# A change to a kernel

A Trainium2 kernel in Tile for eight cores. Each change is traced through the code before it is run; then its result is given, and at the end why.

## The inputs

From the reference program:

~~~python
D_MODEL = 2048
BATCH = 1
SEQ = 512
DEPTH = 1
HEAD_DIM = 128
N_HEADS = D_MODEL // HEAD_DIM
N_HEADS_A = N_HEADS // 2
N_HEADS_B = N_HEADS - N_HEADS_A
WIDTH_A = N_HEADS_A * HEAD_DIM
WIDTH_B = N_HEADS_B * HEAD_DIM
DIL_CONFIGS = ((128, 1), (512, 4), (2048, 16))
DIL_BLOCK = 128
NSA_KV_GROUPS = 2
NSA_HPG = N_HEADS_B // NSA_KV_GROUPS
KV_WIDTH_B = NSA_KV_GROUPS * HEAD_DIM
CMP_BLOCK = 32
CMP_STRIDE = 16
CMP_HIDDEN = 2 * HEAD_DIM
SEL_BLOCK = 64
SEL_TOP_N = 16
SEL_FORCED_LOCAL = 2
SEL_Q_CHUNK = 64
FORCE_BONUS = 1.0e3
WIN_SIZE = 512
WIN_BLOCK = 128
N_GATES = 3
FFN_HIDDEN = -(-(8 * D_MODEL) // (3 * 256)) * 256
RMS_EPS = 1e-6
NEG_INF = -1e30
COL_SIZES = (WIDTH_A, WIDTH_A, WIDTH_A,
             WIDTH_B,
             KV_WIDTH_B, KV_WIDTH_B,
             KV_WIDTH_B, KV_WIDTH_B,
             KV_WIDTH_B, KV_WIDTH_B,
             N_HEADS_B * N_GATES)
P_IN = sum(COL_SIZES)
kernel_name = "hybrid_dilated_nsa_swiglu_block"
def setup_float32(seed: int = 0) -> dict:
    key = jax.random.key(0)
    ks = jax.random.split(key, 20)
    f32 = jnp.float32
    nrm = lambda k, shape, fan_in: jax.random.normal(k, shape, f32) * (fan_in ** -0.5)
    gain = lambda k, shape: 1.0 + 0.02 * jax.random.normal(k, shape, f32)
    return {
        "x": jax.random.normal(ks[0], (BATCH, SEQ, D_MODEL), f32),
        "norm1_g": gain(ks[1], (DEPTH, D_MODEL)),
        "w_in": nrm(ks[2], (DEPTH, D_MODEL, P_IN), D_MODEL),
        "cmp_pe_k": 0.1 * jax.random.normal(ks[3], (DEPTH, CMP_BLOCK, HEAD_DIM), f32),
        "cmp_w1_k": nrm(ks[4], (DEPTH, CMP_BLOCK * HEAD_DIM, CMP_HIDDEN), CMP_BLOCK * HEAD_DIM),
        "cmp_w2_k": nrm(ks[5], (DEPTH, CMP_HIDDEN, HEAD_DIM), CMP_HIDDEN),
        "cmp_pe_v": 0.1 * jax.random.normal(ks[6], (DEPTH, CMP_BLOCK, HEAD_DIM), f32),
        "cmp_w1_v": nrm(ks[7], (DEPTH, CMP_BLOCK * HEAD_DIM, CMP_HIDDEN), CMP_BLOCK * HEAD_DIM),
        "cmp_w2_v": nrm(ks[8], (DEPTH, CMP_HIDDEN, HEAD_DIM), CMP_HIDDEN),
        "grp_norm_a": gain(ks[9], (DEPTH, WIDTH_A)),
        "grp_norm_b": gain(ks[10], (DEPTH, WIDTH_B)),
        "w_out": nrm(ks[11], (DEPTH, WIDTH_A + WIDTH_B, D_MODEL), WIDTH_A + WIDTH_B),
        "norm2_g": gain(ks[12], (DEPTH, D_MODEL)),
        "w_gate": nrm(ks[13], (DEPTH, D_MODEL, FFN_HIDDEN), D_MODEL),
        "w_up": nrm(ks[14], (DEPTH, D_MODEL, FFN_HIDDEN), D_MODEL),
        "w_down": nrm(ks[15], (DEPTH, FFN_HIDDEN, D_MODEL), FFN_HIDDEN),
        "final_g": gain(ks[16], (D_MODEL,)),
    }
def setup_float32(seed=0):
    import zlib
    import numpy as np
    out = dict(_drawn_inputs(seed))
    spreads = {}
    factors = {'norm1_g': 2.71,
     'cmp_pe_k': 8.0,
     'grp_norm_a': 15.389,
     'grp_norm_b': 15.802,
     'norm2_g': 5.2,
     'final_g': 8.433,
     'cmp_pe_v': 3.109}
    for name, (base, spread) in spreads.items():
        noise = np.random.default_rng([zlib.crc32(name.encode()), seed]).standard_normal(out[name].shape)
        drawn = base * np.exp(spread * noise) if base else spread * noise
        out[name] = __import__('jax').numpy.asarray(drawn.astype(out[name].dtype))
    for name, factor in factors.items():
        out[name] = (out[name] * factor).astype(out[name].dtype)
    return out
def setup_inputs():
    return {k: jnp.asarray(v).astype(jnp.bfloat16) for k, v in setup_float32(0).items()}
~~~

## The kernel

This version passes the check below. Parts that the changes do not touch are left out, as marked.

~~~python
import numpy as np
import concourse.bass as bass
from concourse import mybir
from concourse.libnrt import (
    PhysicalAddress,
    get_dma_mask_from_physical,
    logical_to_physical_core_id,
)
BF = mybir.dt.bfloat16
F32 = mybir.dt.float32
ACTF = mybir.ActivationFunctionType
ALU = mybir.AluOpType
AX = mybir.AxisListType
S, D, HD = 512, 2048, 128
FF = 5632
FC = FF // 8
# ... lines 17 to 31 left out
def _tables():
# ... lines 33 to 38 left out
    mult = ((d >= 0) & (d <= 128)).astype(int) + ((d >= 0) & (d % 4 == 0)) + ((d >= 0) & (d % 16 == 0))
    lnm = np.where(mult > 0, np.log(np.maximum(mult, 1)), 0.0)
    t = np.arange(512).reshape(4, 128).T[:, :, None]
# ... lines 42 to 44 left out
    for r in range(8):
        out[r, :, 0:512] = np.where(mult > 0, -sa[r] * d + lnm, NEG)
        out[r, :, 512:1024] = np.where(d >= 0, -sb[r] * d, NEG)
        out[r, :, 1024:] = np.where(rel >= 0, -sb[r] * rel, NEG).reshape(128, 124)
    return out
def _group_plan(node_parity):
    phys_of = [logical_to_physical_core_id(lg, node_parity, trn_type="TRN2") for lg in range(NODE)]
    progs = {}
    for lg, ps in enumerate(phys_of):
        first = lg - lg % 4
        taken, writes = 0, []
        for pd in phys_of[first : first + 4]:
            free = get_dma_mask_from_physical(ps, pd) & ~taken
            mine = [e for e in range(16) if free >> e & 1][:4]
            assert len(mine) == 4
            eng = sum(1 << e for e in mine)
            taken |= eng
            writes.append((pd, eng))
        progs[ps] = (lg % 8, writes)
    return progs
def _group_send(tc, cc, sem, pieces_of_rank):
    plans = {}
    for arm in tc.SwitchCoreId([mybir.EngineType.Pool], n=4 * NODE):
        par = arm.node_id_4 & 1
        if par not in plans:
            plans[par] = _group_plan(par)
        rank, writes = plans[par][arm.pa.phys]
        trs = []
        for pd, eng in writes:
            pa = PhysicalAddress.from_phys(pd)
            pieces = [
                ([src], [bass.Dst(dst, rid=pa.rid, pnc=pa.pnc, write_sem=sem.sem)])
                for src, dst in pieces_of_rank(rank)
            ]
            trs.append(bass.RemoteDMATransfer(dma_engine_mask=eng, pieces=pieces))
        cc.remote_dma_fused(trs)
def kernel(tc, ins, outs):
    nc = tc.nc
    out = outs[0]
    pid = nc.partition_id()
    r4 = pid % 4
    G8 = [list(range(8))]
    v, s, g, te = nc.vector, nc.scalar, nc.gpsimd, nc.tensor
    tabs_d = nc.inline_tensor(_tables(), "biastabs")
    ident_d = nc.inline_tensor(np.eye(128, dtype=np.float32), "ident32")
    bo = np.kron(np.eye(16), np.ones((8, 8))).astype(np.float32)
    sel8_d = nc.inline_tensor(np.tile(np.eye(8, dtype=np.float32), (1, 16)), "sel8")
    blk_d = nc.inline_tensor(bo, "blockones")
    with (
        tc.sbuf_pool(name="cst", bufs=1) as cst,
        tc.sbuf_pool(name="ovl", bufs=1) as ovl,
        tc.sbuf_pool(name="wk", bufs=3) as wk,
        tc.sbuf_pool(name="wp", bufs=8) as wp,
        tc.psum_pool(name="pmm", bufs=2) as pmm,
        tc.psum_pool(name="psc", bufs=2) as psc,
        tc.psum_pool(name="ptp", bufs=2) as ptp,
        tc.psum_pool(name="pac", bufs=2) as pac,
    ):
        T = lambda name, shape, dt=BF: cst.tile(shape, dt, name=name)
        O = lambda name, shape, off, dt=BF: ovl.tile(shape, dt, name=name, offset=off)
        xt = [O(f"xt{i}", [128, D], 40960 + 4096 * i) for i in range(4)]
        ident = T("ident", [128, 128], F32)
        identb = T("identb", [128, 128])
        ones32 = T("ones32", [128, 128], F32)
        vec1, vecs = T("vec1", [16, 128]), T("vecs", [128, 128])
        wd = O("wd", [128, 16, 512], 0)
        wt = O("wt", [128, 16, 196], 16384)
        tabs = T("tabs", [128, 1148], F32)
# ... lines 113 to 119 stand in the diff
        gf8 = O("gf8", [8, 256], 63488)
        sel8 = O("sel8", [8, 128], 64000, F32)
        sel8b = O("sel8b", [8, 128], 64512)
        blk = T("blk", [128, 128], F32)
        x2 = ins["x"][0]
        w_in = ins["w_in"][0].rearrange("(k p) c -> p k c", p=128)
        sy = nc.sync
        flow = []
        def ld(dst, src, depth=3):
            inst = sy.dma_start(out=dst, in_=src)
            if len(flow) >= depth:
                tc.add_manual_dep(
                    inst.ins,
                    flow[-depth].ins.name,
                    mybir.DependencyInfo(mybir.DependencyClass.Sync, mybir.DependencyReason.DATA),
                    reason="bounded prefetch queue",
                )
            flow.append(inst)
        def wcol(dst, off, n):
            ld(dst, w_in[:, :, bass.ds(off, n)])
        ld(xt[0][:], x2[0:128, :])
# ... lines 141 to 147 stand in the diff
        s.dma_start(out=vecs[32:64, :], in_=ins["cmp_pe_k"][0])
        s.dma_start(out=vecs[64:96, :], in_=ins["cmp_pe_v"][0])
        hi3 = (r4 + 1) // 4
        g128 = (pid // 4) * 128
        r2 = r4 // 2
        wcol(wd[:, :, 0:128], r4 * 256 + hi3 * 256 + g128 + 4096, 128)
# ... lines 154 to 179 stand in the diff
        ld(sel8[:], sel8_d[:, :], 2)
        wdv = ins["w_down"][0]
        for j in range(5):
            ld(wdn[:, j, :], wdv[128 * j : 128 * j + 128, :], 2)
        ld(wdn[0:64, 5, :], wdv[640:704, :], 2)
        v.tensor_copy(identb[:], ident[:])
        v.memset(ones32[:], 1.0)
        mhalf = T("mhalf", [128, 8], F32)
        v.memset(mhalf[:], -0.5)
        onesb = T("onesb", [128, 4])
        v.memset(onesb[:], 0.0)
        v.memset(onesb[:, 0:1], 1.0)
        v.memset(onesb[:, 3:4], 1.0)
        vps = ptp.tile([128, 1024], BF, tag="tp")
        te.transpose(vps[:, 0:16], vec1[:], identb[0:16, 0:16])
        g1c = T("g1c", [128, 16], F32)
        v.tensor_copy(g1c[:], vps[:, 0:16])
# ... lines 197 to 211 stand in the diff
                return sems.pop(0)
            def bcast(dst, src, **kw):
                sem = take()
                n = cc.remote_dma_broadcast_einops(dst, src, remote_sem=sem, **kw)
                cc.wait_inc(sem, n, acquire=[dst])
            def rsqrt_cols(dst, src, mul, n):
                tmp = wk.tile([128, 8], F32, tag="rsq")
                v.tensor_scalar(tmp[:, 0:n], src, mul, EPS, op0=ALU.mult, op1=ALU.add)
                g.tensor_tensor(dst, tmp[:, 0:n], mhalf[:, 0:n], op=ALU.pow)
            def bcast_cols(dst, cols, n):
                ps = ptp.tile([128, 512], F32, tag="tp")
                for i in range(n):
                    dg = wk.tile([128, 128], F32, tag="dg32")
                    v.tensor_scalar(dg[:], ident[:], cols[:, i : i + 1], None, op0=ALU.mult)
                    te.matmul(ps[:, 128 * i : 128 * i + 128], ones32[:], dg[:], start=True, stop=True)
                v.tensor_copy(dst, ps[:, 0 : 128 * n])
            xT = O("xT", [128, 16, S], 24576)
            ssq = T("ssq", [128, 4], F32)
            rstd = T("rstd", [128, 4], F32)
            rbc = T("rbc", [128, S], F32)
            junk = O("junk", [128, D], 65536)
            junk2 = T("junk2", [128, 256])
            kvT = T("kvT", [128, S])
            kaT, qaT, qbT = T("kaT", [128, S]), T("qaT", [128, S]), T("qbT", [128, S])
            vA = T("vA", [128, 4, 128])
            vsw = T("vsw", [128, 4, 64])
            gates = T("gates", [128, 4, 3], F32)
            def in_norm(h):
                for i in (2 * h, 2 * h + 1):
                    s.activation(junk[:], xt[i][:], ACTF.Square, accum_out=ssq[:, i : i + 1])
                    for q in range(2):
                        ps = ptp.tile([128, 8, 128], BF, tag="tp")
                        for j in range(8):
                            k = 8 * q + j
                            te.transpose(ps[:, j, :], xt[i][:, 128 * k : 128 * k + 128], identb[:])
                        v.tensor_tensor(
                            xT[:, 8 * q : 8 * q + 8, 128 * i : 128 * i + 128],
                            ps[:],
# ... lines 250 to 255 stand in the diff
                hs = slice(256 * h, 256 * h + 256)
                ps = pmm.tile([128, 512], F32, tag="mm")
                for k in range(16):
                    te.matmul(ps[:, 0:256], wd[:, k, 128 * j : 128 * j + 128], xT[:, k, hs], start=k == 0, stop=k == 15)
                if scl is None:
                    v.tensor_tensor(dst[:, hs], ps[:, 0:256], rbc[:, hs], op=ALU.mult)
                else:
                    v.scalar_tensor_tensor(dst[:, hs], ps[:, 0:256], scl, rbc[:, hs], op0=ALU.mult, op1=ALU.mult)
            def tok(h):
                for i in (2 * h, 2 * h + 1):
                    ps = pmm.tile([128, 512], F32, tag="mm")
                    for k in range(16):
                        te.matmul(ps[:, 0:67], xT[:, k, 128 * i : 128 * i + 128], wt[:, k, 128:195], start=k == 0, stop=k == 15)
                    rc = rstd[:, i : i + 1]
                    s.activation(vsw[:, i, :], ps[:, 0:64], ACTF.Copy, scale=rc)
                    gx = wk.tile([128, 3], F32, tag="gx")
                    v.tensor_scalar(gx[:], ps[:, 64:67], rc, 0.5, op0=ALU.mult, op1=ALU.mult)
                    gt = wk.tile([128, 3], F32, tag="gt")
                    s.activation(gt[:], gx[:], ACTF.Tanh)
                    v.tensor_scalar(gates[:, i, :], gt[:], 0.5, 0.5, op0=ALU.mult, op1=ALU.add)
            def va(h):
                ps = pmm.tile([128, 512], F32, tag="mm")
                for ii in range(2):
                    i = 2 * h + ii
                    for k in range(16):
# ... lines 281 to 349 stand in the diff
                v.tensor_tensor_reduce(sb[:, 0:n], sps, tab, -1.0, 1e20 if floor else 3e38, ALU.add, ALU.min, nm[:])
                pb = wk.tile([128, 512], BF, tag="pb")
                rs = wk.tile([128, 1], F32, tag="rs")
                s.activation(pb[:, 0:n], sb[:, 0:n], ACTF.Exp, bias=nm[:], scale=-1.0, accum_out=rs[:])
                if floor:
                    v.tensor_scalar(rs[:], rs[:], 1e-30, None, op0=ALU.max)
                ri = wk.tile([128, 1], F32, tag="ri")
                v.reciprocal(ri[:], rs[:])
                dg = wk.tile([128, 128], BF, tag="dgb")
                if gate is None:
                    v.tensor_scalar(dg[:], identb[:], ri[:], None, op0=ALU.mult)
# ... lines 361 to 404 stand in the diff
                            mm.append((vt[:, kb, :], ptb[:, 128 * kb : 128 * kb + 128]))
                for j, (l, r) in enumerate(mm):
                    te.matmul(o, l, r, start=j == 0, stop=j == len(mm) - 1)
                kind, i = sts[0][0:2]
                h, a = i // 2, 0 if kind == "A" else 1
                cs = slice(128 * (i % 2), 128 * (i % 2) + 128)
                s.activation(osq[h][a][:, cs], o, ACTF.Square)
                v.tensor_scalar(osend[h][a][:, cs], o, vc[:, 2 + a : 3 + a], None, op0=ALU.mult)
            hres = O("hres", [128, 4, 256], 65536, F32)
            osend = [[O(f"osend{h}{a}", [128, 256], 52224 + 1024 * h + 512 * a) for a in range(2)] for h in range(2)]
            sssend = [[T(f"sssend{h}{a}", [1, 256]) for a in range(2)] for h in range(2)]
            hsend = [O(f"hsend{h}", [128, 2, 256], 54272 + 1024 * h) for h in range(2)]
            s2send = [T(f"s2send{h}", [128, 2], F32) for h in range(2)]
            osq = [[O(f"osq{h}{a}", [128, 256], 56320 + 512 * a) for a in range(2)] for h in range(2)]
            def send_o(h, a):
                ps = pac.tile([128, 512], F32, tag="acc")
                te.matmul(ps[0:1, 0:256], onesb[:, 0:1], osq[h][a][:], start=True, stop=True)
                s.copy(sssend[h][a][:], ps[0:1, 0:256])
                bcast(oall[h][a][:], osend[h][a][:], repeat="R p f -> S p R f")
                bcast(ssall[h][a][:], sssend[h][a][:], repeat="R a f -> S (R a) f")
            def out_part(h, a):
                pss = psc.tile([128, 512], F32, tag="sc")
                for ii in range(2):
                    cs = slice(128 * ii, 128 * ii + 128)
                    te.matmul(pss[:, ii : ii + 1], ssall[h][a][:, cs], onesb[0:8, 0:1], start=True, stop=True)
                ro = wk.tile([128, 2], F32, tag="ro")
                rsqrt_cols(ro[:], pss[:, 0:2], 1.0 / 1024, 2)
                ps = pmm.tile([128, 512], F32, tag="mm")
                for ii in range(2):
                    i = 2 * h + ii
                    cs = slice(128 * ii, 128 * ii + 128)
# ... lines 436 to 441 stand in the diff
                for ii in range(2):
                    i = 2 * h + ii
                    cs = slice(128 * ii, 128 * ii + 128)
                    hh_ = hres[:, i, :]
                    hb = wk.tile([128, 256], BF, tag="hb")
                    v.tensor_copy(hb[:], hh_)
                    s.activation(junk2[:], hh_, ACTF.Square, accum_out=s2send[h][:, ii : ii + 1])
                    pt = ptp.tile([128, 1024], BF, tag="tp")
                    for j in range(2):
                        te.transpose(pt[:, 128 * j : 128 * j + 128], hb[:, 128 * j : 128 * j + 128], identb[:])
                        v.tensor_scalar(hsend[h][:, j, cs], pt[:, 128 * j : 128 * j + 128], vc[:, j : j + 1], None, op0=ALU.mult)
                bcast(hall[h][:].rearrange("p (r a) f -> p r a f", a=2), hsend[h][:], repeat="R p a f -> S p R a f")
                bcast(s2all[h][:], s2send[h][:], repeat="R p a -> S p R a")
            actT = O("actT", [128, 6, S], 57344)
            def ffn_half(h):
                hs = slice(256 * h, 256 * h + 256)
                s2 = wk.tile([128, 2], F32, tag="s2")
                v.tensor_reduce(s2[:], s2all[h][:].rearrange("p r a -> p a r"), axis=AX.X, op=ALU.add)
                r2 = wk.tile([128, 2], F32, tag="r2")
# ... lines 461 to 470 stand in the diff
                    v.tensor_tensor(gg[0:n, :], pg[0:n, 0:256], rb[0:n, :], op=ALU.mult)
                    sg = wk.tile([128, 256], F32, tag="pb", name="sg")
                    s.activation(sg[0:n, :], gg[0:n, :], ACTF.Tanh, scale=0.5)
                    v.scalar_tensor_tensor(gg[0:n, :], sg[0:n, :], 1.0, gg[0:n, :], op0=ALU.add, op1=ALU.mult)
                    return gg
                def act_of(gg, pu, j, n):
                    uu = wp.tile([128, 256], F32, tag="ptb", name="uu")
# ... lines 478 to 487 stand in the diff
                if 0 in cs:
                    pbs[i] = O(f"pbuf{i}", [128, D], 24576 + 4096 * i)
                pb = pbs[i]
                for c in cs:
                    ps = pmm.tile([128, 512], F32, tag="mm")
                    for k in range(6):
                        kk = 128 if k < 5 else 64
                        te.matmul(
                            ps[:], actT[0:kk, k, 128 * i : 128 * i + 128], wdn[0:kk, k, 512 * c : 512 * c + 512],
                            start=k == 0, stop=k == 5,
                        )
                    if c % 2:
                        s.copy(pb[:, 512 * c : 512 * c + 512], ps[:])
                    else:
                        v.tensor_copy(pb[:, 512 * c : 512 * c + 512], ps[:])
            def down_send(i):
                pb = pbs[i]
                own = pb[:, bass.ds(pid * 256, 256)]
                v.tensor_tensor(own, own, hres[:, i, :], op=ALU.add)
                bcast(prec[i][:], pb[:], rearrange="R (S p) (f n) -> S (p f) R n", sizes={"S": 8, "p": 16, "f": 8})
            def fin_sum(i):
                ps = psc.tile([128, 512], F32, tag="sc")
                for r in range(8):
                    te.matmul(ps[:, 0:256], identb[:], prec[i][:, r, :], start=r == 0, stop=r == 7)
                sq = wk.tile([128, 1], F32, tag="sq")
                s.activation(junk2[:], ps[:, 0:256], ACTF.Square, accum_out=sq[:])
                return ps, sq
            def fin_out(i, ps, sq):
                p1 = pac.tile([128, 512], F32, tag="acc")
                te.matmul(p1[:, 0:1], blk[:], sq[:], start=True, stop=True)
                rf = wk.tile([128, 1], F32, tag="rf")
                rsqrt_cols(rf[:], p1[:, 0:1], 1.0 / D, 1)
                fs = O(f"fs{i}", [128, 256], 52224 + 512 * i)
                v.scalar_tensor_tensor(fs[:], ps[:, 0:256], rf[:], gf[:], op0=ALU.mult, op1=ALU.mult)
                bcast(fall[i], fs[:], repeat="R p n -> S p R n")
                ov = out[0, 128 * i : 128 * i + 128, :].rearrange("(r t) (f n) -> t f r n", t=16, f=8)
                sy.dma_start(out=ov, in_=fall[i])
            pbs = {}
            def final_gain():
                v.tensor_copy(sel8b[:], sel8[:])
                gps = ptp.tile([128, 512], F32, tag="tp")
                te.matmul(gps[:, 0:256], sel8b[:], gf8[:], start=True, stop=True)
# ... lines 530 to 599 stand in the diff
                ffn_half(0)
                ffn_half(1)
                final_gain()
                down_cols(0, (0, 1, 2, 3))
                down_send(0)
                for i in range(1, 4):
                    down_cols(i, (0, 1, 2))
                    st = fin_sum(i - 1)
                    down_cols(i, (3,))
                    fin_out(i - 1, *st)
                    down_send(i)
                fin_out(3, *fin_sum(3))
~~~

## The check

Each version is built for the chip and then run in the instruction-level simulator with its race detector on. The run must end, and the outputs must be finite and agree with the reference within bounds. A version can fail by a data race, a semaphore race, a deadlock, NaN or inf, wrong values, a read of memory that it has not written, or a refusal by the build. The simulator fills memory that was never written with NaN and refuses most reads of bytes that still belong to an earlier tile. Tile gives a tile its slot at its first write; tiles of one tag take their slots in the order in which the code first writes them, while other ready work may be reordered; a deadlock over slots is found when the kernel is built.

## Change 1, to the kernel above

~~~diff
--- before.py
+++ after.py
@@ -113,7 +113,8 @@
         w1k, w1v = O("w1k", [128, 8, 256], 57344), O("w1v", [128, 8, 256], 61440)
         w2k, w2v = T("w2k", [128, 2, 128]), T("w2v", [128, 2, 128])
         wo = T("wo", [128, 16, 256])
-        wgu = [O("wgu0", [128, 4, 2 * FC], 40960)] + [T(f"wgu{i}", [128, 4, 2 * FC]) for i in range(1, 4)]
+        wga = [O("wga0", [128, 4, 768], 40960)] + [T(f"wga{i}", [128, 4, 768]) for i in range(1, 4)]
+        wgb = [O("wgb0", [128, 4, 640], 47104)] + [T(f"wgb{i}", [128, 4, 640]) for i in range(1, 4)]
         wdn = O("wdn", [128, 6, D], 0)
         xown = T("xown", [128, 4, 256])
         gf = O("gf", [128, 256], 64768)
@@ -141,7 +142,8 @@
         s.dma_start(out=ident[:], in_=ident_d[:, :])
         g.memset(vecs[:], 0.0)
         ld(vec1[:], ins["norm1_g"][0].rearrange("(k p) -> k p", p=128))
-        ld(xt[1][:], x2[128:256, :])
+        for i in range(1, 4):
+            ld(xt[i][:], x2[128 * i : 128 * i + 128, :])
         s.dma_start(out=vecs[0:2, :], in_=ins["norm2_g"][0].rearrange("(k p) -> k p", p=128))
         s.dma_start(out=vecs[2:3, :], in_=ins["grp_norm_a"][0:1, :])
         s.dma_start(out=vecs[3:4, :], in_=ins["grp_norm_b"][0:1, :])
@@ -154,26 +156,27 @@
         wcol(wt[:, :, 128:192], r2 * 384 + r4 * 64 + g128 + 4864, 64)
         wcol(wt[:, :, 192:195], pid * 3 + 5632, 3)
         wcol(wd[:, :, 384:512], pid * 128 + 3072, 128)
-        ld(xt[2][:], x2[256:384, :])
-        ld(xt[3][:], x2[384:512, :])
         ld(tabs[:], tabs_d[bass.ds(pid, 1), :, :].squeeze(0))
         for w1, nm in ((w1k, "cmp_w1_k"), (w1v, "cmp_w1_v")):
             ld(w1[:], ins[nm][0].rearrange("(l p) c -> p l c", p=128)[:, bass.ds(r4 * 8, 8), :])
-        wcol(wt[:, :, 0:128], pid * 128 + 2048, 128)
         wcol(wd[:, :, 128:256], pid * 128 + 1024, 128)
         wcol(wd[:, :, 256:384], pid * 128, 128)
         for w2, nm in ((w2k, "cmp_w2_k"), (w2v, "cmp_w2_v")):
             ld(w2[:], ins[nm][0].rearrange("(j p) c -> p j c", p=128))
+        wcol(wt[:, :, 0:128], pid * 128 + 2048, 128)
         wov = ins["w_out"][0].rearrange("(k p) c -> p k c", p=128)
-        for k in (0, 8):
-            ld(wo[:, k : k + 8, :], wov[:, k : k + 8, :], 2)
+        for k in (8, 12, 0, 4):
+            ld(wo[:, k : k + 4, :], wov[:, k : k + 4, :])
         ld(xown[:], x2.rearrange("(i p) c -> p i c", p=128)[:, :, bass.ds(pid * 256, 256)], 2)
         wgv = ins["w_gate"][0].rearrange("(k p) c -> p k c", p=128)
         wuv = ins["w_up"][0].rearrange("(k p) c -> p k c", p=128)
-        for k in range(0, 16, 4):
-            ld(wgu[k // 4][:, :, 0:704], wgv[:, k : k + 4, :], 2)
-            ld(wgu[k // 4][:, :, 704:768], wuv[:, k : k + 4, 640:704], 2)
-            ld(wgu[k // 4][:, :, 768:1408], wuv[:, k : k + 4, 0:640], 2)
+        for q in range(4):
+            ld(wga[q][:, :, 0:384], wgv[:, 4 * q : 4 * q + 4, 0:384], 2)
+            ld(wga[q][:, :, 384:768], wuv[:, 4 * q : 4 * q + 4, 0:384], 2)
+        for q in range(4):
+            ld(wgb[q][:, :, 0:320], wgv[:, 4 * q : 4 * q + 4, 384:704], 2)
+            ld(wgb[q][:, :, 320:384], wuv[:, 4 * q : 4 * q + 4, 640:704], 2)
+            ld(wgb[q][:, :, 384:640], wuv[:, 4 * q : 4 * q + 4, 384:640], 2)
         ld(blk[:], blk_d[:, :], 2)
         gfv = ins["final_g"].rearrange("(f n) -> f n", f=8)
         ld(gf8[:], gfv, 2)
@@ -197,15 +200,14 @@
         vc = T("vc", [128, 128], F32)
         kT = [T(f"kT{t}", [128, 528]) for t in range(4)]
         vS, vW = T("vS", [128, 4, 128]), T("vW", [128, 4, 128])
-        NB = (15, 16)
-        hpr = [T(f"hpr{h}", [128, 4, 4 * NB[h]], F32) for h in range(2)]
+        hpr = T("hpr", [128, 4, 124], F32)
         oall = [[T(f"oall{h}{a}", [128, 8, 256]) for a in range(2)] for h in range(2)]
         ssall = [[T(f"ssall{h}{a}", [8, 256]) for a in range(2)] for h in range(2)]
         hall = [T(f"hall{h}", [128, 16, 256]) for h in range(2)]
         s2all = [T(f"s2all{h}", [128, 8, 2], F32) for h in range(2)]
         prec = [oall[h][a] for h in range(2) for a in range(2)]
         fall = [hall[i // 2][:, 8 * (i % 2) : 8 * (i % 2) + 8, :] for i in range(4)]
-        shared = kT + [vS, vW] + hpr + oall[0] + oall[1] + ssall[0] + ssall[1] + hall + s2all
+        shared = kT + [vS, vW, hpr] + oall[0] + oall[1] + ssall[0] + ssall[1] + hall + s2all
         with tc.collective(replica_groups=G8, shared_outs=[b[:] for b in shared], sems=24) as cc:
             sems = list(cc.sems)
             def take():
@@ -250,6 +252,7 @@
                             g1c[:, 8 * q : 8 * q + 8].unsqueeze(2).to_broadcast([128, 8, 128]),
                             op=ALU.mult,
                         )
+            def in_rstd(h):
                 rsqrt_cols(rstd[:, 2 * h : 2 * h + 2], ssq[:, 2 * h : 2 * h + 2], 1.0 / D, 2)
                 bcast_cols(rbc[:, 256 * h : 256 * h + 256], rstd[:, 2 * h : 2 * h + 2], 2)
             def dmaj(h, j, dst, scl):
@@ -281,69 +284,58 @@
                         te.matmul(
                             ps[:, 128 * ii : 128 * ii + 128], xT[:, k, 128 * i : 128 * i + 128], wt[:, k, 0:128], start=k == 0, stop=k == 15
                         )
+                for ii in range(2):
+                    i = 2 * h + ii
                     s.activation(vA[:, i, :], ps[:, 128 * ii : 128 * ii + 128], ACTF.Copy, scale=rstd[:, i : i + 1])
             def vec_cols():
                 vps2 = ptp.tile([128, 1024], BF, tag="tp")
                 te.transpose(vps2[:, 0:128], vecs[:], identb[:])
                 v.tensor_copy(vc[:], vps2[:, 0:128])
-            def send_kv(h):
-                hs = slice(256 * h, 256 * h + 256)
+            def send_kv():
                 sem = take()
                 def pieces(rank):
                     r = rank % 4
-                    pc = [(kvT[:, hs], kT[r][:, hs])]
                     dst = (vS, vW)[r // 2]
                     c = 64 * (r % 2)
-                    for i in (2 * h, 2 * h + 1):
+                    pc = [(kvT[:], kT[r][:, 0:S])]
+                    for i in range(4):
                         pc.append((vsw[:, i, :], dst[:, i, c : c + 64]))
                     return pc
                 _group_send(tc, cc, sem, pieces)
-                cc.wait_inc(
-                    sem, 16, acquire=[t[:, hs] for t in kT] + [t[:, 2 * h : 2 * h + 2, :] for t in (vS, vW)], expected_ns=2500
-                )
+                cc.wait_inc(sem, 16, acquire=[t[:, 0:S] for t in kT] + [vS[:], vW[:]], expected_ns=2500)
             kcmp = T("kcmp", [128, 31])
-            vcmp = [T("vcmp0", [15, 128]), T("vcmp1", [31, 128])]
+            vcmp = T("vcmp", [31, 128])
             hh = T("hh", [128, 2, 2, 31])
-            def compress1(h):
-                nb, c0 = NB[h], 15 * h
-                kp = O(f"kp{h}", [128, 2, 8, 16], 69632 + 512 * h)
+            def compress1():
+                kp = O("kp", [128, 2, 8, 31], 69632)
                 ps = pac.tile([128, 512], F32, tag="acc")
                 for t, w1 in enumerate((w1k, w1v)):
-                    src = kT[t][:, bass.ds(r4 * 8 + 16 * c0, 16 * nb)].rearrange("p (c l) -> p l c", l=16)[:, 0:8, :]
-                    pe = vc[:, bass.ds(r4 * 8 + 32 + 32 * t, 8)].unsqueeze(2).to_broadcast([128, 8, nb])
-                    v.tensor_tensor(kp[:, t, :, 0:nb], src, pe, op=ALU.add)
+                    src = kT[t][:, bass.ds(r4 * 8, 496)].rearrange("p (c l) -> p l c", l=16)[:, 0:8, :]
+                    pe = vc[:, bass.ds(r4 * 8 + 32 + 32 * t, 8)].unsqueeze(2).to_broadcast([128, 8, 31])
+                    v.tensor_tensor(kp[:, t, :, :], src, pe, op=ALU.add)
                     for j in range(2):
-                        o = (2 * t + j) * nb
+                        o = (2 * t + j) * 31
                         for l in range(8):
-                            te.matmul(
-                                ps[:, o : o + nb], w1[:, l, 128 * j : 128 * j + 128], kp[:, t, l, 0:nb], start=l == 0, stop=l == 7
-                            )
-                hs = O(f"hs{h}", [128, 4 * nb], 70656 + 256 * h, F32)
-                v.tensor_copy(hs[:], ps[:, 0 : 4 * nb])
+                            te.matmul(ps[:, o : o + 31], w1[:, l, 128 * j : 128 * j + 128], kp[:, t, l, :], start=l == 0, stop=l == 7)
+                hs = O("hs", [128, 124], 70656, F32)
+                v.tensor_copy(hs[:], ps[:, 0:124])
                 sem = take()
-                _group_send(tc, cc, sem, lambda rank: [(hs[:], hpr[h][:, rank % 4, :])])
-                cc.wait_inc(sem, 16, acquire=[hpr[h][:]], expected_ns=2500)
-            def compress2(h):
-                nb, c0 = NB[h], 15 * h
-                hx = wk.tile([128, 64], F32, tag="hx")
-                v.tensor_reduce(hx[:, 0 : 4 * nb], hpr[h][:].rearrange("p r f -> p f r"), axis=AX.X, op=ALU.add)
-                th = wk.tile([128, 64], F32, tag="th")
-                s.activation(th[:, 0 : 4 * nb], hx[:, 0 : 4 * nb], ACTF.Tanh, scale=0.5)
-                v.tensor_scalar(th[:, 0 : 4 * nb], th[:, 0 : 4 * nb], 0.5, 0.5, op0=ALU.mult, op1=ALU.add)
-                v.tensor_tensor(
-                    hh[:, :, :, c0 : c0 + nb],
-                    hx[:, 0 : 4 * nb].rearrange("p (t j c) -> p t j c", t=2, j=2),
-                    th[:, 0 : 4 * nb].rearrange("p (t j c) -> p t j c", t=2, j=2),
-                    op=ALU.mult,
-                )
+                _group_send(tc, cc, sem, lambda rank: [(hs[:], hpr[:, rank % 4, :])])
+                cc.wait_inc(sem, 16, acquire=[hpr[:]], expected_ns=2500)
+            def compress2():
+                hx = wk.tile([128, 124], F32, tag="hx")
+                v.tensor_reduce(hx[:], hpr[:].rearrange("p r f -> p f r"), axis=AX.X, op=ALU.add)
+                th = wk.tile([128, 124], F32, tag="th")
+                s.activation(th[:], hx[:], ACTF.Tanh, scale=0.5)
+                v.tensor_scalar(th[:], th[:], 0.5, 0.5, op0=ALU.mult, op1=ALU.add)
+                v.tensor_tensor(hh[:].rearrange("p t j c -> p (t j c)"), hx[:], th[:], op=ALU.mult)
                 ps = pac.tile([128, 512], F32, tag="acc")
                 for j in range(2):
-                    te.matmul(ps[:, 0:nb], w2k[:, j, :], hh[:, 0, j, c0 : c0 + nb], start=j == 0, stop=j == 1)
-                n = c0 + nb
+                    te.matmul(ps[:, 0:31], w2k[:, j, :], hh[:, 0, j, :], start=j == 0, stop=j == 1)
                 for j in range(2):
-                    te.matmul(ps[0:n, 128:256], hh[:, 1, j, 0:n], w2v[:, j, :], start=j == 0, stop=j == 1)
-                s.copy(kcmp[:, c0 : c0 + nb], ps[:, 0:nb])
-                s.copy(vcmp[h][:], ps[0:n, 128:256])
+                    te.matmul(ps[0:31, 128:256], hh[:, 1, j, :], w2v[:, j, :], start=j == 0, stop=j == 1)
+                s.copy(kcmp[:], ps[:, 0:31])
+                s.copy(vcmp[:], ps[0:31, 128:256])
             def soft(sps, n, tab, gate, floor):
                 sb = wk.tile([128, 512], F32, tag="sb")
                 nm = wk.tile([128, 1], F32, tag="nm")
@@ -361,44 +353,59 @@
                 else:
                     v.tensor_scalar(dg[:], identb[:], ri[:], gate, op0=ALU.mult, op1=ALU.mult)
                 return pb, dg
-            def Sc(kind, i):
-                h = i // 2
-                sps = psc.tile([128, 512], F32, tag="sc")
+            def score_of(kind, i):
                 qs = slice(128 * i, 128 * i + 128)
                 if kind == "C":
-                    n, qT, kk = (15, 31)[h], qbT, kcmp
-                    tab, gate = tabs[:, 1024 + 31 * i : 1024 + 31 * i + n], gates[:, i, 0:1]
-                else:
-                    n = 128 * (i + 1)
-                    qT, kk = {"A": (qaT, kaT), "S": (qbT, kT[2]), "W": (qbT, kT[3])}[kind]
-                    t0 = (0 if kind == "A" else 512) + 384 - 128 * i
-                    tab = tabs[:, t0 : t0 + n]
-                    gate = {"A": None, "S": gates[:, i, 1:2], "W": gates[:, i, 2:3]}[kind]
-                te.matmul(sps[:, 0:n], qT[:, qs], kk[:, 0:n], start=True, stop=True)
-                pb, dg = soft(sps[:, 0:n], n, tab, gate, kind == "C")
-                return [kind, i, n, pb, dg]
-            def P(st):
-                kind, i, n, pb, dg = st
+                    n = 15 if i < 2 else 31
+                    return n, qbT[:, qs], kcmp[:, 0:n], tabs[:, 1024 + 31 * i : 1024 + 31 * i + n], gates[:, i, 0:1]
+                n = 128 * (i + 1)
+                qT, kk, t0, gate = {
+                    "A": (qaT, kaT, 0, None),
+                    "S": (qbT, kT[2], 512, gates[:, i, 1:2]),
+                    "W": (qbT, kT[3], 512, gates[:, i, 2:3]),
+                }[kind]
+                t0 += 384 - 128 * i
+                return n, qT[:, qs], kk[:, 0:n], tabs[:, t0 : t0 + n], gate
+            def Sc(kinds, i):
+                sps = psc.tile([128, 512], F32, tag="sc")
+                o, todo, sts = 0, [], []
+                for kind in kinds:
+                    n, q, k, tab, gate = score_of(kind, i)
+                    te.matmul(sps[:, o : o + n], q, k, start=True, stop=True)
+                    todo.append((kind, n, sps[:, o : o + n], tab, gate))
+                    o += n
+                for kind, n, sp, tab, gate in todo:
+                    pb, dg = soft(sp, n, tab, gate, kind == "C")
+                    sts.append([kind, i, n, pb, dg])
+                return sts
+            def P(sts, eng):
                 pt = ptp.tile([128, 512], F32, tag="tp")
                 ptb = wp.tile([128, 512], BF, tag="ptb")
-                if kind == "C":
-                    te.matmul(pt[0:n, 0:128], pb[:, 0:n], dg[:], start=True, stop=True)
-                    v.tensor_copy(ptb[0:n, 0:128], pt[0:n, 0:128])
+                o = 0
+                for st in sts:
+                    kind, i, n, pb, dg = st
+                    if kind == "C":
+                        te.matmul(pt[0:n, 0:128], pb[:, 0:n], dg[:], start=True, stop=True)
+                        st.append(ptb[0:n, 0:128])
+                    else:
+                        for kb in range(i + 1):
+                            te.matmul(
+                                pt[:, o + 128 * kb : o + 128 * kb + 128], pb[:, 128 * kb : 128 * kb + 128], dg[:], start=True, stop=True
+                            )
+                        st.append(ptb[:, o : o + n])
+                        o += n
+                rows, cols = (sts[0][2], 128) if sts[0][0] == "C" else (128, o)
+                if eng is s:
+                    s.copy(ptb[0:rows, 0:cols], pt[0:rows, 0:cols])
                 else:
-                    for kb in range(i + 1):
-                        te.matmul(pt[:, 128 * kb : 128 * kb + 128], pb[:, 128 * kb : 128 * kb + 128], dg[:], start=True, stop=True)
-                    if kind == "W":
-                        v.tensor_copy(ptb[:, 0:n], pt[:, 0:n])
-                    else:
-                        s.copy(ptb[:, 0:n], pt[:, 0:n])
-                st.append(ptb)
+                    v.tensor_copy(ptb[0:rows, 0:cols], pt[0:rows, 0:cols])
             def V(sts):
                 ops = pac.tile([128, 512], F32, tag="acc")
                 o = ops[:, 0:128]
                 mm = []
                 for kind, i, n, pb, dg, ptb in sts:
                     if kind == "C":
-                        mm.append((vcmp[i // 2][:], ptb[0:n, 0:128]))
+                        mm.append((vcmp[0:n, :], ptb))
                     else:
                         vt = {"A": vA, "S": vS, "W": vW}[kind]
                         for kb in range(i + 1):
@@ -436,6 +443,9 @@
                     po = ps[:, 256 * ii : 256 * ii + 256]
                     for r in range(8):
                         te.matmul(po, oall[h][a][:, r, cs], wo[:, 8 * a + r, :], start=r == 0, stop=r == 7)
+                for ii in range(2):
+                    i = 2 * h + ii
+                    po = ps[:, 256 * ii : 256 * ii + 256]
                     base = xown[:, i, :] if a == 1 else hres[:, i, :]
                     v.scalar_tensor_tensor(hres[:, i, :], po, ro[:, ii : ii + 1], base, op0=ALU.mult, op1=ALU.add)
             def out_fin(h):
@@ -461,10 +471,10 @@
                 rsqrt_cols(r2[:], s2[:], 1.0 / D, 2)
                 rb = O(f"rb{h}", [128, 256], 69632 + 1024 * h, F32)
                 bcast_cols(rb[:], r2, 2)
-                def proj(c0):
+                def proj(w4, c0):
                     ps = pmm.tile([128, 512], F32, tag="mm")
                     for k in range(16):
-                        te.matmul(ps[:, 0:256], wgu[k // 4][:, k % 4, c0 : c0 + 128], hall[h][:, k, :], start=k == 0, stop=k == 15)
+                        te.matmul(ps[:, 0:256], w4[k // 4][:, k % 4, c0 : c0 + 128], hall[h][:, k, :], start=k == 0, stop=k == 15)
                     return ps
                 def gate_of(pg, n):
                     gg = wk.tile([128, 256], F32, tag="sb", name="gg")
@@ -478,10 +488,11 @@
                     v.scalar_tensor_tensor(uu[0:n, :], pu, 0.5, rb[0:n, :], op0=ALU.mult, op1=ALU.mult)
                     v.tensor_tensor(actT[0:n, j, hs], gg[0:n, :], uu[0:n, :], op=ALU.mult)
                 for j in range(5):
-                    gg = gate_of(proj(128 * j), 128)
-                    pu = proj(768 + 128 * j)
+                    w4, g0, u0 = (wga, 128 * j, 384 + 128 * j) if j < 3 else (wgb, 128 * j - 384, 128 * j)
+                    gg = gate_of(proj(w4, g0), 128)
+                    pu = proj(w4, u0)
                     act_of(gg, pu[:, 0:256], j, 128)
-                pg = proj(640)
+                pg = proj(wgb, 256)
                 gg = gate_of(pg, 64)
                 act_of(gg, pg[64:128, 0:256], 5, 64)
             def down_cols(i, cs):
@@ -530,70 +541,66 @@
                 v.tensor_copy(gf[:], gps[:, 0:256])
             with tc.manual_schedule(engines={mybir.EngineType.PE}):
                 in_norm(0)
+                in_norm(1)
                 dmaj(0, 0, kvT, None)
+                in_rstd(0)
+                dmaj(1, 0, kvT, None)
+                in_rstd(1)
                 vec_cols()
                 tok(0)
-                send_kv(0)
+                tok(1)
+                send_kv()
                 dmaj(0, 3, qbT, SCALE)
-                in_norm(1)
-                dmaj(1, 0, kvT, None)
-                tok(1)
-                send_kv(1)
-                s0, s1 = Sc("S", 0), Sc("S", 1)
                 dmaj(1, 3, qbT, SCALE)
-                P(s0)
-                w0 = Sc("W", 0)
-                P(s1)
-                w1_ = Sc("W", 1)
-                compress1(0)
-                P(w0)
-                P(w1_)
+                b0 = Sc("SW", 0)
+                b1 = Sc("SW", 1)
+                compress1()
+                P(b0, s)
+                P(b1, s)
                 s2 = Sc("S", 2)
-                va(0)
-                P(s2)
                 w2_ = Sc("W", 2)
-                compress2(0)
-                c0 = Sc("C", 0)
-                P(w2_)
-                c1 = Sc("C", 1)
-                compress1(1)
-                P(c0)
-                P(c1)
-                V([s0, w0, c0])
-                V([s1, w1_, c1])
-                send_o(0, 1)
                 dmaj(0, 1, kaT, None)
+                P(s2, s)
+                P(w2_, v)
                 s3 = Sc("S", 3)
                 w3 = Sc("W", 3)
-                va(1)
-                P(s3)
-                P(w3)
-                compress2(1)
+                compress2()
                 dmaj(0, 2, qaT, SCALE)
+                c0, c1 = Sc("C", 0), Sc("C", 1)
+                P(s3, s)
+                P(w3, v)
+                P(c0, v)
+                P(c1, v)
+                a0 = Sc("A", 0)
+                a1 = Sc("A", 1)
+                V(b0 + c0)
+                V(b1 + c1)
+                send_o(0, 1)
                 c2, c3 = Sc("C", 2), Sc("C", 3)
-                a0 = Sc("A", 0)
-                P(c2)
-                a1 = Sc("A", 1)
-                P(c3)
-                V([s2, w2_, c2])
-                V([s3, w3, c3])
-                P(a0)
-                P(a1)
+                P(a0, s)
+                P(a1, s)
+                va(0)
+                P(c2, v)
+                P(c3, v)
+                V(a0)
+                V(a1)
+                send_o(0, 0)
+                V(s2 + w2_ + c2)
+                V(s3 + w3 + c3)
                 send_o(1, 1)
-                V([a0])
-                V([a1])
-                send_o(0, 0)
                 dmaj(1, 1, kaT, None)
                 dmaj(1, 2, qaT, SCALE)
+                a2 = Sc("A", 2)
+                a3 = Sc("A", 3)
+                va(1)
                 out_part(0, 1)
-                a2, a3 = Sc("A", 2), Sc("A", 3)
+                P(a2, s)
+                P(a3, s)
+                V(a2)
+                V(a3)
+                send_o(1, 0)
+                out_part(0, 0)
                 out_part(1, 1)
-                P(a2)
-                P(a3)
-                out_part(0, 0)
-                V([a2])
-                V([a3])
-                send_o(1, 0)
                 out_fin(0)
                 out_part(1, 0)
                 out_fin(1)
~~~

### Trace

1. The hunks, in order.
 - `wgu` becomes `wga` (768 columns) and `wgb` (640 columns).
 - The `xt[1..3]` loads move up.
 - The `wt[:, :, 0:128]`, `wo`, gate and up loads are reordered.
 - `hpr` becomes one [128,4,124] tile.
 - `in_norm` is split, and its tail becomes `in_rstd(h)`, which writes `rstd` and `rbc`.
 - `va` moves its activations after both matmul groups.
 - `send_kv`, `compress1`, `compress2` lose their halves; `kp`, `hs`, `vcmp`, `hx`, `th` are resized.
 - `Sc` and `P` take several kinds and share a PSUM bank, and `V` reads the new states.
 - `out_part` splits its loop.
 - `ffn_half` indexes `wga`/`wgb`.
 - The PE call order is rewritten.

2. Weight tiles. `wga0` takes 4·768·2 = 6144 bytes, 40960 to 47104. `wgb0` takes 4·640·2 = 5120, 47104 to 52224, where `osend00` begins. Columns: j=0 reads gate 0 and up 384; j=2 reads gate 256 and up 640. j=3 uses `wgb` at 0 and 384; j=4 at 128 and 512, which are gate 512:640 and up 512:640. `proj(wgb, 256)` gets gate 640:704 in rows 0 to 63 and up 640:704 in rows 64 to 127, matching `pg[64:128, 0:256]`. Every column read has a load.

3. Load order. Could a load wait on work that needs a later load? `wga0` waits for `xt[0]` and `xt[1]` to be finished, whose loads are earlier. `gf8` at 63488 waits for `w1v`'s reads in `compress1`, fed by earlier loads. `wdn` waits for the last uses of `wd` and `wt`, also loaded earlier. `wo` in (8, 12, 0, 4) by fours covers 0 to 15. No cycle appears.

4. The split of `in_norm`. The removed tail was `rsqrt_cols(rstd[:, 2 * h ...])` and `bcast_cols(rbc[:, 256 * h ...], ...)`; both now stand under `def in_rstd(h):`. The calls are:
 `in_norm(0)`, `in_norm(1)`, `dmaj(0, 0, kvT, None)`, `in_rstd(0)`, `dmaj(1, 0, kvT, None)`, `in_rstd(1)`.
 Who writes `rbc` before the first `dmaj`? With `scl is None`, `dmaj` executes `v.tensor_tensor(dst[:, hs], ps[:, 0:256], rbc[:, hs], op=ALU.mult)`. For h=0 this reads `rbc[:, 0:256]`. `rbc = T("rbc", [128, S], F32)` carries no write. The printed earlier calls are `in_norm(0)` and `in_norm(1)`, whose visible body writes `junk`, `ssq`, `ps` and `xT`. The only writer of `rbc` is `bcast_cols` inside `in_rstd`, called afterwards.

5. Could scheduling put the later write first? Dependencies follow the order in which code records accesses: the read recorded first makes the later `v.tensor_copy(dst, ps[:, 0 : 128 * n])` a write after a read, which must follow it. `tc.manual_schedule` names only the PE engine and fixes matmul order; it does not turn that edge round. `dmaj` is a plain function whose vector instruction is emitted in the same call as its matmuls, so nothing is deferred. The first `dmaj` reads 256 columns of a tile with no first write, hence no slot. The second repeats this: `in_rstd(0)` wrote only columns 0:256, and `dmaj(1, 0, ...)` reads 256:512. This does not close. Were the read allowed, NaN would go into `kvT`, then `kT`.

6. `send_kv`. One semaphore; four sources with four engines each give 16, as `wait_inc(sem, 16, ...)` expects. Pieces rise from three to five, but the old sends with three pieces and with one both expected 16. Acquired ranges cover `kT[:, 0:S]`, `vS`, `vW`. Semaphores taken: 1 + 1 + 8 + 4 + 4 + 4 = 22 of 24.

7. `compress1`. `kp` takes 2·8·31·2 = 992 bytes, 69632 to 70624; `hs` 496 bytes, 70656 to 71152. The largest source column is 24 + 30·16 + 7 = 511, inside the received 512. PSUM columns reach 124. `hpr` is 1984 bytes against 960 + 1024 before. `vcmp[0:n, :]` for n=15 reads rows all written by `s.copy(vcmp[:], ...)`.

8. Shared score banks. `Sc("SW", 1)` fills 256 + 256 = 512 columns, one bank, both matmuls being recorded before the vector reads. Each start clears flags over the bank, and the Trainium skill's PSUM page says only bits are cleared, not data; no accumulation is open there. In `va` and `out_part`, the first group is likewise complete before the second starts.

9. Slots. Does a fourth outstanding `pb` in 3 slots block? `b0` and `b1` make four; the fourth exponential waits for `P(b0)`, whose matmuls need only the first two. `s3, w3, c0, c1` and `a0, a1, c2, c3` resolve in the same manner, since score matmuls need only `psc`, freed by the vector reduction. `ptb` peaks at eight before the first `V`: b0, b1, s2, w2_, s3, w3, c0, c1. Four are then freed and a0, a1, c2, c3 take them, with slots coming from a free pool. Eight suffice.

10. Space. `hx` and `th` grow by 240 bytes in three buffers each, about 1.4 KiB; `vcmp` loses 256 bytes. The growth is small, so it likely fits; no sum is made here.

11. Weighing. The one fault found is in steps 4 and 5: `rbc` is read by the first `dmaj` before anything in the printed code writes it. It is certain on every schedule, because program order itself places the read first, and it occurs near the kernel's beginning. The forecast is a refusal as a read of unwritten memory, ahead of any NaN it would otherwise spread.

Verdict before the run: it reads memory that it has not written, or goes out of bounds (chance of passing: 4 in 100).

### Result

The version read memory that it had not written, or went out of bounds.

~~~text
concourse.bass_interp.WorkerFailure: Worker process crashed during simulation: 1 (exit code 1), 2 (exit code 1), 3 (exit code 1), 4 (exit code 1), 5 (exit code 1), 7 (exit code 1), 8 (exit code 1)
Worker 1 raised RuntimeError: Attempt to read data for sbuf tensor rbc_253 (id: 64) accessed memory that's uninitialized
(The other workers' errors are in this exception's `raised`, and on stderr.)
~~~

## Trying a fix

Step 4 found this fault: `rbc_253` in worker 1's RuntimeError is the tile `rbc`, read by `dmaj(0, 0, kvT, None)` before `in_rstd(0)`. A repair that keeps the changed PE order must record the `rbc` write between the matmuls and multiply; `dmaj(1, 0, kvT, None)` gets it too.

~~~diff
--- before.py
+++ after.py
@@ -261,4 +261,6 @@
                 for k in range(16):
                     te.matmul(ps[:, 0:256], wd[:, k, 128 * j : 128 * j + 128], xT[:, k, hs], start=k == 0, stop=k == 15)
+                if j == 0:
+                    in_rstd(h)
                 if scl is None:
                     v.tensor_tensor(dst[:, hs], ps[:, 0:256], rbc[:, hs], op=ALU.mult)
@@ -544,7 +546,5 @@
                 in_norm(1)
                 dmaj(0, 0, kvT, None)
-                in_rstd(0)
                 dmaj(1, 0, kvT, None)
-                in_rstd(1)
                 vec_cols()
                 tok(0)
~~~

Each `j == 0` call now writes its half of `rbc` after its matmuls and before its multiply, and later `dmaj` calls find both halves written. The broadcast takes a `ptp` bank while the projection holds a `pmm` bank, so no slot cycle arises and no space is added. The remaining risk is a fault further on, in the five-piece send or the shared score banks, which the early stop hid. Those counts look sound. Chance of passing: 83 in 100.

The patched version passed the check.

The run confirms that `rbc` is now written before both of its first reads, and that the send and the score banks pass the simulator; the patched version was not run on a chip. The patch cures the fault. It gives up none of the PE order that the change set out, because `in_rstd(h)` still follows the sixteen matmuls of its `dmaj`. Calling `in_rstd(h)` before `dmaj(h, 0, kvT, None)` would also record the write first, but it would change that order.

## Why change 1 failed

The deciding rule is that dependencies follow the order in which the code records accesses, so a write recorded after a read must follow it and cannot supply it. The rule comes from the code's order, and the message bears it out. Before the change, the tail of `in_norm(h)` protected these lines. A result on a chip would be harmed too: by the code, the projection would be scaled by whatever bytes lay in that memory, giving a wrong `kvT`.

The trace in hindsight. The forecast was right, and steps 4 and 5 decided it: they found the only printed writer of `rbc` called after its first reader.

Step 1 is false in one phrase, "The `xt[1..3]` loads move up": `xt[1]` was already loaded right after `vec1` and keeps its place, so only the loads of `xt[2]` and `xt[3]` move. Step 5's "hence no slot" is not borne out by the run: the build finished, and the simulator reported uninitialized memory in a placed tensor. The pass of the patched version settles the doubts closed in steps 2, 3 and 6 to 10 for the check only.

To carry over. When a helper is split so that its tail runs later, check for each buffer the tail writes that no call now placed between the two parts needs the values that the tail writes there.
